# A change to a kernel

A Trainium2 kernel in raw Bass. Each change is traced through the code before it is run; then its result is given, and at the end why.

## The inputs

From the reference program:

~~~python
D_MODEL = 2048
BATCH = 1
SEQ = 256
DEPTH = 2
N_MEM = 256
EPS = 1e-6
N_EVEN = (DEPTH + 1) // 2
N_ODD = DEPTH // 2
SB_HEADS = 4
SB_HEAD_DIM = 256
SB_WIDTH = SB_HEADS * SB_HEAD_DIM
SB_BLOCK = 128
SB_MASK_VALUE = -1e4
POOL_WINDOWS = (2, 4, 8, 16)
POOL_GROUPS = len(POOL_WINDOWS)
POOL_WIDTH = D_MODEL - SB_WIDTH
POOL_GROUP_DIM = POOL_WIDTH // POOL_GROUPS
EVEN_IN = 3 * SB_WIDTH + POOL_WIDTH
GLA_HEADS = 4
GLA_KEY_DIM = D_MODEL // 2
GLA_VAL_DIM = D_MODEL
GLA_HK = GLA_KEY_DIM // GLA_HEADS
GLA_HV = GLA_VAL_DIM // GLA_HEADS
GLA_GATE_RANK = 16
GLA_GATE_NORMALIZER = 16.0
GLA_CHUNK = 64
ODD_IN = 2 * GLA_KEY_DIM + 2 * GLA_VAL_DIM + GLA_GATE_RANK
X_HEADS = 4
X_HEAD_DIM = D_MODEL // X_HEADS
D_FF = -(-8 * D_MODEL // (3 * 256)) * 256
kernel_name = "stickbreak_pool_gla_hybrid_trunk"
F32 = jnp.float32
_drawn_inputs = setup_inputs
def setup_inputs(seed: int = 0) -> dict:
    key = jax.random.key(seed)
    ks = jax.random.split(key, 20)
    def nrm(k, shape, fan_in):
        return jax.random.normal(k, shape, F32) * (fan_in ** -0.5)
    D = D_MODEL
    return {
        "x": jax.random.normal(ks[0], (BATCH, SEQ, D), F32),
        "mem": jax.random.normal(ks[1], (BATCH, N_MEM, D), F32),
        "norms": 1.0 + 0.1 * jax.random.normal(ks[2], (DEPTH, 6, D), F32),
        "mem_norm": 1.0 + 0.1 * jax.random.normal(ks[3], (D,), F32),
        "even_w_in": nrm(ks[4], (N_EVEN, D, EVEN_IN), D),
        "pool_w": nrm(ks[5], (N_EVEN, POOL_GROUPS, POOL_GROUP_DIM, POOL_GROUP_DIM), POOL_GROUP_DIM),
        "pool_scale": 1.0 + 0.1 * jax.random.normal(ks[6], (N_EVEN, POOL_WIDTH), F32),
        "even_w_out": nrm(ks[7], (N_EVEN, D, D), D),
        "odd_w_in": nrm(ks[8], (N_ODD, D, ODD_IN), D),
        "gla_gate_w": nrm(ks[9], (N_ODD, GLA_GATE_RANK, GLA_KEY_DIM), GLA_GATE_RANK),
        "gla_gate_b": 0.1 * jax.random.normal(ks[10], (N_ODD, GLA_KEY_DIM), F32),
        "gla_gnorm": 1.0 + 0.1 * jax.random.normal(ks[11], (N_ODD, GLA_HV), F32),
        "odd_w_out": nrm(ks[12], (N_ODD, GLA_VAL_DIM, D), GLA_VAL_DIM),
        "xattn_wq": nrm(ks[13], (DEPTH, D, D), D),
        "xattn_wk": nrm(ks[14], (DEPTH, D, D), D),
        "xattn_wv": nrm(ks[15], (DEPTH, D, D), D),
        "xattn_wo": nrm(ks[16], (DEPTH, D, D), D),
        "ffn_w_gate": nrm(ks[17], (DEPTH, D, D_FF), D),
        "ffn_w_up": nrm(ks[18], (DEPTH, D, D_FF), D),
        "ffn_w_down": nrm(ks[19], (DEPTH, D_FF, D), D_FF),
    }
def setup_inputs(seed=0):
    import zlib
    import numpy as np
    out = dict(_drawn_inputs(seed))
    spreads = {}
    factors = {}
    for name, (base, spread) in spreads.items():
        noise = np.random.default_rng([zlib.crc32(name.encode()), seed]).standard_normal(out[name].shape)
        drawn = base * np.exp(spread * noise) if base else spread * noise
        out[name] = __import__('jax').numpy.asarray(drawn.astype(out[name].dtype))
    for name, factor in factors.items():
        out[name] = (out[name] * factor).astype(out[name].dtype)
    return out
~~~

## The kernel

This version passes the check below. Parts that the changes do not touch are left out, as marked.

~~~python
from collections import namedtuple
from contextlib import ExitStack
import concourse.bass as bass
from concourse import mybir
F32 = mybir.dt.float32
F32R = mybir.dt.float32r
ALU = mybir.AluOpType
ACT = mybir.ActivationFunctionType
AX_X = mybir.AxisListType.X
P = 128
NB = 512
EPS = 1e-6
MASKED = -1e4
CHUNK = 2048
W_SLOTS = 4
HALF = CHUNK // 2
WIDE = 5
WORK = 4
# ... lines 19 to 21 left out
def build(nc, x, mem, norms, mem_norm, even_w_in, pool_w, pool_scale, even_w_out, odd_w_in, gate_w,
          gate_b, gnorm, odd_w_out, wq, wk, wv, wo, w_gate, w_up, w_down, out):
    T, D = x.shape
    MT = T // P
    KT = D // P
# ... lines 27 to 29 left out
    SBH, SBD = 4, 256
    SBW = SBH * SBD
    GH, GK, GV, CH = 4, 256, 512, 64
    NCH = T // CH
# ... lines 34 to 36 left out
    plan = {}
# ... lines 38 to 43 left out
        before = 4 * g - sum(1 for k in loaded_sums if k < g)
# ... lines 45 to 48 left out
    SECOND = (0, 1)
# ... lines 50 to 63 left out
        return st._replace(c=st.c + B_CHUNK, n=st.n + B_LOAD, g=st.g + 1)
    def stage(name, seven=(), rounds=0, sets=None, taken=True, uses=0):
        pl = plan[name] = dict(at, strips=[])
# ... lines 67 to 146 left out
        pl, k = (plan["gla_qk_end"], 0) if name == "gla_qk" and i else (plan[name], i)
# ... lines 148 to 156 left out
    with ExitStack() as ctx:
        cursor = [(nc.sbuf_base + 31) // 32 * 32]
        def place(name, shape, dt, offset):
            return nc.alloc_sbuf_tensor_at(name, [P] + shape, dt, offset=offset)
# ... lines 161 to 169 left out
        KB = 1024
# ... lines 171 to 178 left out
        stage_at = cursor[0]
        nat = sb("nat", [2, MT, NB])
        area = cursor[0]
        cursor[0] += 56 * KB
        pre_gain = place("pre_gain", [D], F32, stage_at)
        gain = place("gain", [D], F32, area + 48 * KB)
        gate_raw = place("gate_raw", [GH * GK], F32, area + 40 * KB)
        gate_st = place("gate_st", [GH * GK], F32R, area + 44 * KB)
        GATE_ROWS = 5 * RANK
        gw_raw = place("gw_raw", [KT, RANK], F32, area + 24 * KB)
        gw_hi = place("gw_hi", [KT, GATE_ROWS], F32R, area + 25 * KB)
        a_s = place("a_s", [T], F32, area + 30 * KB)
        a_st = place("a_st", [T], F32R, area + 31 * KB)
        gw_lo = place("gw_lo", [KT, GATE_ROWS], F32R, area + 32 * KB)
        rst_diag = place("rst_diag", [MT, P], F32, area + 37 * KB)
        rst_row = place("rst_row", [T], F32, area + 38 * KB)
        gnorm_sb = place("gnorm_sb", [GV], F32, area + 54 * KB)
        gla_e = place("gla_e", [8, NCH, CH], F32, stage_at)
        gla_sc = place("gla_sc", [GH, MT, T], F32, stage_at)
        memx = place("memx", [MT, D], F32, area + 16 * KB)
        y = place("y", [MT, D], F32, area)
        xg = place("xg", [MT, D], F32, area + 16 * KB)
        hx = place("hx", [MT, D], F32, area + 32 * KB)
        kx = place("kx", [KT, T], F32, area + 16 * KB)
        vx = place("vx", [MT, D], F32, area + 32 * KB)
        qx = place("qx", [KT, T], F32, area)
        px = place("px", [XH, MT, T], F32, area + 48 * KB)
        pxt = place("pxt", [XH, MT, T], F32, area + 16 * KB)
        qk = place("qk", [KT, T], F32, area)
        vu = place("vu", [MT, D], F32, area + 16 * KB)
        zs = place("zs", [SBH, 384], F32, area + 32 * KB)
        sp_t = place("sp_t", [SBH, 384], F32, area + 38 * KB)
        band = place("band", [4, MT, T], F32, area + 44 * KB)
        pooled = place("pooled", [8, T], F32, area)
        pw = place("pw", [4, 2, 256], F32, area + 8 * KB)
        gv = place("gv", [MT, D], F32, area + 16 * KB)
        gr = place("gr", [MT, D], F32, area + 32 * KB)
        qi = place("qi", [8, NCH, CH], F32, area + 32 * KB)
        ki = place("ki", [8, NCH, CH], F32, area + 40 * KB)
        gb = place("gb", [8, NCH, CH], F32, area + 48 * KB)
        qd = place("qd", [3, 8, CH], F32, area + 48 * KB)
        gate_u = place("gate_u", [8, T], F32, area + 32 * KB)
        mid = place("mid", [FT, T], F32, area)
        raw = place("raw", [MT, 2 * NB], F32, area)
        def left_of(i, m):
            return nat[:, 0, m, :] if i else raw[:, 0, m * NB:(m + 1) * NB]
        token_sums = {}
        for where, base, sum_at in (("x", xres_at, xres_at), ("v", area + 32 * KB, area + 32 * KB),
                                    ("kept", xres_at, area + 16 * KB)):
            token_sums[where] = (place(f"s_sum_{where}", [4, 4, P], F32, sum_at),
                                 place(f"s_hi_{where}", [4, 4, P], F32R, base + 8 * KB),
                                 place(f"s_lo_{where}", [4, 4, P], F32R, base))
        token_sums["second"] = (place("s_sum_second", [4, 4, P], F32, area + 48 * KB),
# ... lines 232 to 248 left out
        part = sb("part", [MT])
        rst_both = sb("rst_both", [2, MT])
        rst, rst_mem = rst_both[:, 0, :], rst_both[:, 1, :]
# ... lines 252 to 265 left out
        ps = ctx.enter_context(nc.psum_tensor("ps", [P, 8, NB], F32))
# ... lines 267 to 284 left out
        bank_free = [sem(f"bank_free{i}") for i in range(8)]
        work_full = [None] * WORK + [sem(f"work_full{i}") for i in range(WORK, 8)]
# ... lines 287 to 297 left out
        gnorm_in = sem("gnorm_in")
# ... lines 299 to 333 left out
        e_used = sem("e_used")
        sc_raw = sem("sc_raw")
# ... lines 336 to 350 left out
        def stepper(eng, s):
            n = [0]
            def then(ins):
                n[0] += 1
                ins.then_inc(s, 1)
                eng.wait_ge(s, n[0])
# ... lines 357 to 363 left out
        def last_quad(st, chunks=None):
# ... lines 365 to 375 left out
        def _(sp):
# ... lines 377 to 391 left out
            def strip(st, w0, col0, w1, col1):
# ... lines 393 to 395 left out
                for k, (q, s) in enumerate(order):
                    w, col = ((w0, col0), (w1, col1))[q]
                    load(st.n + k, cut(w, s)[:, :, col:col + NB])
            def strips(name, w, col0=0):
                for i, st in enumerate(plan[name]["strips"]):
                    col = col0 + i * 2 * NB
# ... lines 402 to 410 left out
            for l in range(LAYERS):
# ... lines 412 to 416 left out
                    strips("gla_qk", odd_w_in)
                    strips("gla_v", odd_w_in, 2 * GH * GK)
                    strips("gla_r", odd_w_in, 2 * GH * GK + GH * GV)
# ... lines 420 to 424 left out
                for i, st in enumerate(plan[f"down{l}"]["strips"]):
# ... lines 426 to 430 left out
                    for k, (q, s) in enumerate(order):
                        col = (2 * i + q) * NB
# ... lines 433 to 438 left out
        def _(pool):
            then = stepper(pool, pool_step)
            def load_gain(row):
                pool.dma_start(gain[:], row.partition_broadcast(P)).then_inc(gain_in, 16)
            def load_pre_gain(row):
                pool.dma_start(pre_gain[:], row.partition_broadcast(P)).then_inc(pre_gain_in, 16)
            then(nc.gpsimd.memset(ident[:], 0.0))
            nc.gpsimd.affine_select(out=ident[:], in_=ident[:], compare_op=ALU.not_equal, fill=1.0, base=0,
                                    pattern=[[-1, P]], channel_multiplier=1).then_inc(consts_done, 1)
# ... lines 448 to 450 left out
            nc.gpsimd.affine_select(out=tri[:], in_=ones[:], compare_op=ALU.is_ge, fill=0.0, base=0,
                                    pattern=[[-1, P]], channel_multiplier=1).then_inc(consts_done, 1)
# ... lines 453 to 472 left out
            def sum_f4(name, i, w, col0=0):
                st = strip_of(name, i)
                col = col0 + (2 * i + 1) * NB
                pool.wait_ge(add_done, added(st.g, "S"))
                pool.dma_start(wide[(st.n + B12) % WIDE][:].rearrange("p (k n) -> p k n", k=4),
                               w[NB:2 * NB, col:col + NB].rearrange("(k p) n -> p k n", p=P),
                               accum_op=ALU.add).then_inc(f4_in, 16)
# ... lines 480 to 483 left out
            pool.wait_ge(work_full[7], plan[f"mk{LAYERS - 1}"]["rf"] + 2)
# ... lines 485 to 492 left out
            base = 3 + 4 + (2 << 3) - 1
            pool.wait_ge(pool_step, base)
            nc.gpsimd.affine_select(out=band[:], in_=band[:], compare_op=ALU.is_ge, fill=0.0, base=0,
                                    pattern=[[0, 4], [-P, MT], [1, T]], channel_multiplier=-1)\
                .then_inc(pool_step, 1)
            pool.wait_ge(pool_step, base + 1)
            for g in range(4):
                nc.gpsimd.affine_select(out=band[:, g, :, :], in_=band[:, g, :, :], compare_op=ALU.is_ge,
                                        fill=0.0, base=(2 << g) - 1, pattern=[[P, MT], [-1, T]],
                                        channel_multiplier=1).then_inc(consts_done, 1)
            nc.gpsimd.memset(eps_later[:], EPS).then_inc(eps_done, 1)
            pool.wait_ge(eps_done, 1)
            nc.gpsimd.affine_select(out=eps_later[:], in_=eps_later[:], compare_op=ALU.is_gt, fill=1e30, base=0,
                                    pattern=[[0, 1]], channel_multiplier=1).then_inc(eps_done, 1)
            for part, n_q in ((slice(0, T), T), (slice(T, 384), P)):
                pool.wait_ge(z_done, SBH)
                nc.gpsimd.affine_select(out=zs[:, :, part], in_=zs[:, :, part], compare_op=ALU.is_gt,
                                        fill=MASKED, base=0, pattern=[[0, SBH], [1, n_q]],
                                        channel_multiplier=-1).then_inc(z_masked, 1)
# ... lines 512 to 515 left out
            for l in range(LAYERS):
                if l == 0:
                    load_pre_gain(norms[0, 2])
                    pool.wait_ge(w_used, sums_used("sb_vu", 1))
                    pool.dma_start(xres[:], x.rearrange("(m p) n -> p m n", p=P)).then_inc(x_again, 16)
                    pool.wait_ge(bank_free[7], plan["pool_map"]["r"] + 2)
                    load_gain(norms[0, 1])
# ... lines 523 to 531 stand in the diff
                        nc.gpsimd.affine_select(out=part, in_=part, compare_op=ALU.is_ge, fill=0.0, base=0,
                                                pattern=[[0, GH], [1, T - q0]], channel_multiplier=-1)\
                            .then_inc(sc_done, 1)
                    sum_f4("gla_r", 1, odd_w_in, 2 * GH * GK + GH * GV)
                    pool.wait_ge(osq_done, 1)
                    nc.gpsimd.tensor_tensor(orstd[:], ovar[:], half[:], ALU.pow).then_inc(oroot_done, 1)
                    pool.wait_ge(gnorm_used, 1)
                    load_gain(norms[1, 1])
                    load_pre_gain(norms[1, 2])
                    reload_x("gla_qk", sums_used("gla_r", 1))
                    pool.wait_ge(o_done, MT)
# ... lines 543 to 580 left out
        def _(act):
            then = stepper(act, act_step)
# ... lines 583 to 587 left out
            def hi(c, src):
                act.wait_ge(w_used, c + 1)
                nc.scalar.activation(w_hi[:, c % W_SLOTS, :], src, ACT.Copy).then_inc(hi_done, 2)
            def split(st, s):
                hi(st.c + s, landed(st.n + s))
            def split_halves(st, s, halves=range(2)):
# ... lines 594 to 600 left out
                for h in halves:
                    if c == 0 and h:
                        landed(0)
                    part = slice(h * HALF, (h + 1) * HALF)
                    nc.scalar.activation(w_hi[:, c % W_SLOTS, part], src[:, part], ACT.Copy).then_inc(hi_done, 1)
            nothing = lambda: None
            def lead(st, before_1=nothing, before_3=nothing, before_2=nothing):
                if st.g is None:
                    split(st, 0)
                    before_1()
                    split(st, 1)
                    split(st, 2)
                    before_3()
                    split(st, 3)
                    return
                hi(st.c, landed(st.n + B11))
                before_1()
                act.wait_ge(add_done, added(st.g, "S"))
                hi(st.c + 1, w_sum[:, (st.c + 1) % W_SLOTS, :])
                before_2()
                act.wait_ge(add_done, added(st.g, "F2"))
                hi(st.c + 2, wide[(st.n + B11) % WIDE][:])
                before_3()
                hi(st.c + 3, landed(st.n + B21))
# ... lines 625 to 633 left out
            def rest11(st, q_sb, p5_sb, reuse=(), before_5=nothing, before_9=nothing, scale=None, at_end=nothing,
                       before_8=nothing):
                c, g = st.c, st.g
                seven(st, q_sb, p5_sb, reuse, before_5, scale)
                split_wide = lambda j: hi(c + j, landed(st.n + j - 3))
                split_wide(7)
                before_8()
                snap_5(st)
                split_wide(8)
                before_9()
                split_wide(9)
                split_wide(10)
                at_end()
# ... lines 647 to 750 left out
            def natural(st, dst, col, nxt, before_5=nothing, before_1=nothing, before_9=nothing, at_end=nothing,
                        scale=None, before_3=nothing, before_7=nothing):
                left, right = slice(col, col + NB), slice(col + NB, col + 2 * NB)
                if st.g is None:
                    rest8(st, before_5, lambda: (take_m0(st, 0, dst[:, 0, left], scale)(), before_7()))
                    lead(nxt, before_1, take_m0(st, 1, dst[:, 0, right], scale))
                    return
                rest11(st, dst[:, 0, right], dst[:, 1, right], (), before_5, before_9, scale)
                at_end()
                lead(nxt, lambda: left_banks(st, (dst[:, 0, left], dst[:, 1, left]), scale=scale), before_3)
            banks_squared = [0]
            def square_banks(banks, m):
                for b, part in banks:
                    banks_squared[0] += 1
                    act.wait_ge(y_scaled, banks_squared[0])
                    bank = ps[:, b, :]
# ... lines 767 to 795 left out
            def output(name, st_next, nxt):
# ... lines 797 to 799 left out
                def take_right():
                    for m in range(MT):
# ... lines 802 to 805 left out
                        cols, bank = slice(NB, 2 * NB), ps[:, 2 + m, :]
# ... lines 807 to 828 left out
            def round_mem(b, halves):
                act.wait_ge(vec_done, 1)
                for j in range(2):
                    bank = WORK + 2 * (b % 2) + j
# ... lines 833 to 855 left out
            for l in range(LAYERS):
# ... lines 857 to 859 left out
                if l == 0:
                    take_k = transposed("mk0", kx, mv[0], before_9=x_square(0),
                                        at_end=x_square(1), scale=rst_mem, pre="mem_norm")
# ... lines 863 to 880 left out
            for l in range(LAYERS):
                if l == 0:
# ... lines 883 to 887 left out
                    def scores():
                        for h in range(SBH):
                            act.wait_ge(work_full[WORK + h], plan["sb_z"]["rf"] + 1)
# ... lines 891 to 893 left out
                            act.sem_inc(bank_free[WORK + h], 1)
# ... lines 895 to 906 left out
                    for b in (4, 6):
                        act.wait_ge(work_full[b], pl["rf"] + 1)
# ... lines 909 to 913 left out
                else:
                    def gate_rank():
                        act.wait_ge(gate_in, 16 * 4)
                        nc.scalar.activation(
                            gw_hi[:].rearrange("p k (r j) -> p k r j", j=RANK),
                            gw_raw[:].unsqueeze(2).broadcast_to([P, KT, 5, RANK]), ACT.Copy).then_inc(gw_done, 1)
                        nc.scalar.activation(gate_st[0:80, :], gate_raw[0:80, :], ACT.Copy).then_inc(gw_done, 1)
                    def root_row():
                        act.wait_ge(work_full[5], plan["gla_a"]["rf"] + 1)
                        nc.scalar.activation(rst_row[0:80, :], ps[0:80, 5, 0:T], ACT.Copy).then_inc(rst_turned, 1)
                        act.sem_inc(bank_free[5], 1)
                    def rank_hi():
                        act.wait_ge(a_done, 1)
                        nc.scalar.activation(a_st[0:80, :], a_s[0:80, :], ACT.Copy).then_inc(a_done, 1)
                    def gate_parts():
                        for t in range(8):
                            b, j = WORK + t // 2, t % 2
                            part = ps[:, b, j * T:(j + 1) * T]
                            act.wait_ge(work_full[b], plan["gla_g"]["rf"] + 1)
# ... lines 933 to 942 left out
                    v_strips, r_strips = plan["gla_v"]["strips"], plan["gla_r"]["strips"]
# ... lines 944 to 947 left out
                    def exp_chunks():
                        act.wait_ge(gate_done, 1)
                        then(nc.scalar.activation(qi[:], gla_e[:], ACT.Exp, scale=s16))
                        nc.scalar.activation(ki[:], gla_e[:], ACT.Exp, scale=-s16).then_inc(e_done, 1)
                    def exp_state():
                        act.wait_ge(e_used, 1)
                        nc.scalar.activation(gla_e[:], gla_e[:], ACT.Exp, scale=s16).then_inc(e_done, 1)
                        nc.scalar.activation(dec[:], gb[:, :, :, CH - 1], ACT.Exp, scale=s16).then_inc(e_done, 1)
                    def exp_query():
# ... lines 957 to 975 stand in the diff
                        nc.scalar.activation(gr[:, m, NB:2 * NB], gr[:, m, NB:2 * NB], ACT.Silu).then_inc(r_done, 1)
                    def square_heads(heads):
                        for h in heads:
                            for m in range(MT):
                                b = WORK + 2 * (h % 2) + m
# ... lines 981 to 985 left out
                    def silu_r(q, m):
                        if m == 0:
                            act.wait_ge(m0_done, r1.a + q + 1)
                        else:
                            act.wait_ge(w_used, r1.c + 9 + 2 * q + W_SLOTS)
                        col = (2 + q) * NB
                        nc.scalar.activation(gr[:, m, col:col + NB], ps[:, 2 * q + m, :], ACT.Silu,
                                             scale=by_token(rst, m)).then_inc(bank_free[2 * q + m], 1)
# ... lines 994 to 1008 left out
                def take_pt(h):
                    act.wait_ge(work_full[WORK + h], plan[f"x_pt{l}"]["rf"] + 1)
                    nc.scalar.activation(pxt[:, h, :, :], ps[:, WORK + h, :].rearrange("p (k t) -> p k t", t=T), ACT.Copy)\
                        .then_inc(bank_free[WORK + h], 1)
                for h in range(XH):
# ... lines 1014 to 1024 left out
                    act.sem_inc(bank_free[WORK + h], 1)
                take_pt(2)
                for g in range(8):
                    act.wait_ge(pv_done, 8 * l + g + 1)
                    nc.scalar.activation(act_hi[:, 2 * g:2 * g + 2, :], ps[:, g % 4, :].rearrange("p (k t) -> p k t", t=T),
                                         ACT.Copy).then_inc(hi_ev, 1)
# ... lines 1031 to 1047 left out
                def take_mid(i):
                    for b in range(WORK, 8):
                        act.wait_ge(work_full[b], pl["rf"] + i + 1)
# ... lines 1051 to 1061 left out
                def first_tiles():
                    act.wait_ge(w_used, sums_used(f"gu{l}", STRIPS - 1))
                    nc.scalar.activation(act_hi[:, 0:8, :], mid[:, 0:8, :], ACT.Copy).then_inc(mid_hi, 1)
# ... lines 1065 to 1082 left out
                def take_raw(q):
                    for m in range(MT):
# ... lines 1085 to 1088 left out
                        bank = ps[:, 2 * q + m, :]
# ... lines 1090 to 1143 left out
        def _(dve):
            then = stepper(dve, dve_step)
            def src_of(n):
                return wide[n % WIDE][:]
            def split(st, s, halves=None):
# ... lines 1149 to 1153 left out
                for h in halves:
                    part = slice(h * HALF, (h + 1) * HALF)
# ... lines 1156 to 1163 left out
            def add(out, a, b):
                nc.vector.tensor_tensor(out, a, b, ALU.add).then_inc(add_done, 1)
            def loaded(n):
                dve.wait_ge(wide_full[n % WIDE], 16 * (n // WIDE + 1))
            nothing = lambda: None
            def lead(st, before_1=nothing, before_3=nothing, before_2=nothing, second=nothing):
                if st.g is None:
                    split(st, 0)
                    before_1()
                    split(st, 1)
                    split(st, 2)
                    before_3()
                    split(st, 3)
                    return
                c, g = st.c, st.g
                b11, b12, b22, b21 = (src_of(st.n + k) for k in range(4))
                lo(c, b11)
                before_1()
                loaded(st.n + B11)
                loaded(st.n + B12)
                dve.wait_ge(w_used, c + 2)
                add(w_sum[:, (c + 1) % W_SLOTS, :], b11, b12)
                loaded(st.n + B22)
                dve.wait_ge(add_done, added(g, "S"))
                if g in loaded_sums:
                    add(b11, b22, w_sum[:, (c + 1) % W_SLOTS, :])
                else:
                    add(b12, b22, b12)
                    dve.wait_ge(add_done, added(g, "F4"))
                    add(b11, b12, b11)
                before_2()
                lo(c + 1, w_sum[:, (c + 1) % W_SLOTS, :])
                second()
                lo(c + 2, b11)
                before_3()
                lo(c + 3, b21)
# ... lines 1200 to 1207 left out
            def rest11(st, before_5=nothing, before_7=nothing, before_9=nothing):
                c, g = st.c, st.g
                b11, b12, b22, b21 = (src_of(st.n + k) for k in range(4))
                dve.wait_ge(add_done, added(g, "F2"))
                add(b21, b11, b21)
                lo(c + 4, b12)
                before_5()
                lo(c + 5, b22)
                lo(c + 6, b21)
                before_7()
                for j in range(7, SUMMED):
                    if j == 9:
                        before_9()
                    lo(c + j, src_of(st.n + j - 3))
            def snaps_to_banks(st, q_sb, p5_sb):
                dve.wait_ge(snap, 5 * st.g + 5)
                nc.vector.tensor_tensor(ps[:, 3, :], ps[:, 3, :], p5_sb, ALU.add).then_inc(snaps_added, 1)
                dve.wait_ge(w_used, st.c + 6 + W_SLOTS)
                nc.vector.tensor_tensor(ps[:, 2, :], ps[:, 2, :], q_sb, ALU.add).then_inc(snaps_added, 1)
            def right_banks(st, dsts, scale=None):
                dve.wait_ge(snap, 5 * st.g + 5)
                for m in range(MT):
                    if m == 0:
                        dve.wait_ge(m0_done, st.a + 2)
                    else:
                        dve.wait_ge(w_used, st.c + SUMMED + W_SLOTS)
                    bank = ps[:, 2 + m, :]
                    ins = nc.vector.tensor_tensor(dsts[m], bank, dsts[m], ALU.add) if scale is None else \
                        nc.vector.scalar_tensor_tensor(out=dsts[m], in0=bank, scalar=scale[:, m:m + 1],
                                                       in1=dsts[m], op0=ALU.mult, op1=ALU.add)
                    ins.then_inc(bank_free[2 + m], 1)
            def token_adds(name):
                s_sum = sums_of(name)[0]
                def first():
                    if name == "sb_qk":
                        dve.wait_ge(w_used, sums_used("mv1", 1))
                    if name[:5] == "x_out":
                        dve.wait_ge(x_kept, kept_count(name))
                    for t, (k, m) in enumerate(((0, 0), (4, 0), (4, 1), (0, 1))):
                        tiles = (slice(None), slice(k, k + 4), slice(m * P, (m + 1) * P))
                        ins = nc.vector.tensor_tensor(s_sum[:, t, :, :], act_hi[tiles].bitcast(F32),
                                                      act_lo[tiles].bitcast(F32), ALU.add)
# ... lines 1250 to 1289 left out
            def take_m1(st, q, dst, scale=None):
                def run():
                    dve.wait_ge(w_used, st.c + 4 * q + 4 + W_SLOTS)
                    src = ps[:, 2 * q + 1, :]
                    ins = nc.vector.tensor_copy(dst, src) if scale is None else \
                        nc.vector.tensor_scalar(dst, src, scale[:, 1:2], None, ALU.mult)
                    ins.then_inc(bank_free[2 * q + 1], 1)
                return run
# ... lines 1298 to 1322 left out
            def natural(st, dst, col, nxt, before_5=nothing, before_7=nothing, before_1=nothing, at_end=nothing,
                        scale=None, before_3=nothing):
                right = slice(col + NB, col + 2 * NB)
                if st.g is None:
                    rest8(st, before_5, take_m1(st, 0, dst[:, 1, col:col + NB], scale))
                    lead(nxt, before_1, take_m1(st, 1, dst[:, 1, right], scale))
                    at_end()
                    return
                rest11(st, before_5, before_7)
                lead(nxt, before_1, lambda: (before_3(), right_banks(st, (dst[:, 0, right], dst[:, 1, right]), scale)))
# ... lines 1333 to 1342 left out
            def h_update(m):
                nc.vector.scalar_tensor_tensor(out=hx[:, m, :], in0=hx[:, m, :], scalar=rstd[:, m:m + 1],
                                               in1=xg[:, m, :], op0=ALU.mult, op1=ALU.add).then_inc(h_done, 1)
            def x_update(m):
                nc.vector.scalar_tensor_tensor(out=xres[:, m, :], in0=y[:, m, :], scalar=rstd[:, m:m + 1],
                                               in1=xres[:, m, :], op0=ALU.mult, op1=ALU.add).then_inc(x_done, 1)
# ... lines 1349 to 1524 left out
            def rest_mem(b, halves):
                e0 = hi_ev_at["mem_norm"]
                for j in range(2):
                    bank = WORK + 2 * (b % 2) + j
# ... lines 1529 to 1562 left out
            for l in range(LAYERS):
                if l == 0:
# ... lines 1565 to 1567 left out
                    def band_less_one():
                        dve.wait_ge(consts_done, 8)
                        for k in range(MT):
                            part = band[:, :, k, k * P:(k + 1) * P]
                            nc.vector.tensor_tensor(part, part, ident[:].unsqueeze(1).broadcast_to([P, 4, P]),
                                                    ALU.subtract).then_inc(band_done, 1)
                    def soft_plus():
                        dve.wait_ge(l_done, 1)
                        nc.vector.scalar_tensor_tensor(out=sp_t[:], in0=zs[:], scalar=0.0, in1=sp_t[:],
                                                       op0=ALU.max, op1=ALU.add).then_inc(sp_done, 1)
                    natural(vu_strips[0], vu, 0, vu_strips[1], take_k, band_less_one, soft_plus)
                    def log_weights():
                        for h in range(SBH):
                            dve.wait_ge(work_full[WORK + h], plan["sb_sum"]["rf"] + 1)
# ... lines 1582 to 1584 left out
                            dve.sem_inc(bank_free[WORK + h], 1)
# ... lines 1586 to 1588 left out
                    for b in (5, 7):
                        dve.wait_ge(work_full[b], pl["rf"] + 1)
# ... lines 1591 to 1594 left out
                else:
# ... lines 1596 to 1609 left out
                    def rank_scaled():
                        dve.wait_ge(work_full[4], plan["gla_a"]["rf"] + 1)
# ... lines 1612 to 1614 left out
                        dve.sem_inc(bank_free[4], 1)
# ... lines 1616 to 1619 left out
                    v_strips, r_strips = plan["gla_v"]["strips"], plan["gla_r"]["strips"]
# ... lines 1621 to 1639 left out
                    qt = qk[:, 0:8, :].rearrange("p k t -> p (k t)")
                    kt_ = qk[:, 8:16, :].rearrange("p k t -> p (k t)")
                    flat = lambda tns: tns[:].rearrange("p k c t -> p (k c t)")
                    def state_gates():
                        dve.wait_ge(e_done, 1)
                        nc.vector.tensor_tensor(fours(gla_e), bc(CH - 1), fours(gb), ALU.subtract)\
                            .then_inc(e_used, 1)
                    def chunk_forms():
                        nc.vector.scalar_tensor_tensor(out=flat(qi), in0=flat(qi), scalar=GK ** -0.5, in1=qt,
                                                       op0=ALU.mult, op1=ALU.mult)
                        nc.vector.tensor_tensor(flat(ki), flat(ki), kt_, ALU.mult)
                    def state_keys():
                        dve.wait_ge(e_done, 3)
                        nc.vector.tensor_tensor(kt_, kt_, flat(gla_e), ALU.mult).then_inc(e_used, 1)
                    def state_queries():
                        dve.wait_ge(e_done, 4)
                        then(nc.vector.scalar_tensor_tensor(out=qt, in0=flat(gla_e), scalar=GK ** -0.5, in1=qt,
                                                            op0=ALU.mult, op1=ALU.mult))
                    def decayed_queries():
                        then(nc.vector.tensor_tensor(dec3[:].unsqueeze(2), dec[:, :, 1:2], dec[:, :, 2:3],
                                                     ALU.mult))
                        q4 = qk[:, 0:8, :].rearrange("p k (c t) -> p k c t", t=CH)
                        for j, (cq, d) in enumerate(((2, dec[:, :, 1:2]), (3, dec[:, :, 2:3]),
                                                     (3, dec3[:].unsqueeze(2)))):
                            ins = nc.vector.tensor_tensor(qd[:, j, :, :], q4[:, :, cq, :],
                                                          d.broadcast_to([P, 8, CH]), ALU.mult)
                        ins.then_inc(e_used, 1)
                    v0 = v_strips[0]
                    gate_sum()
# ... lines 1669 to 1680 stand in the diff
                            b = WORK + 2 * (h % 2) + m
                            dve.wait_ge(work_full[b], pl["rf"] + h // 2 + 1)
                            nc.vector.tensor_copy(y[:, m, h * GV:(h + 1) * GV], ps[:, b, :])\
                                .then_inc(o_copied, 1)
                    def head_roots():
                        for b in range(WORK, 8):
                            dve.wait_ge(bank_free[b], plan["gla_o"]["r"] + 3)
                        nc.vector.tensor_scalar(ovar[:], ossq[:], 1.0 / GV, EPS, ALU.mult, ALU.add)\
                            .then_inc(osq_done, 1)
                    def normed_heads():
                        dve.wait_ge(oroot_done, 1)
                        dve.wait_ge(gnorm_in, 16)
# ... lines 1693 to 1699 left out
                    def times_gate(m, q, cols):
                        dve.wait_ge(bank_free[2 * q + m], r1.u + 2)
# ... lines 1702 to 1704 left out
                    def last_gate(m):
                        times_gate(m, 1, slice(3 * NB, 4 * NB)).then_inc(o_done, 1)
# ... lines 1707 to 1724 left out
                def score_scales():
                    root_ready()
                    nc.vector.tensor_scalar(xs_scale, rst, XD ** -0.5, None, ALU.mult).then_inc(xs_ready, 1)
                    nc.vector.tensor_scalar(xs_less, rst, -XD ** -0.5, None, ALU.mult).then_inc(xs_ready, 1)
                take_q = transposed(f"xq{l}", qx, strip_of(f"x_out{l}"), late, second=score_scales)
                def largest(h):
                    dve.wait_ge(work_full[WORK + h], plan[f"x_s{l}"]["rf"] + 1)
# ... lines 1732 to 1741 left out
                def take_pt(h):
                    dve.wait_ge(work_full[WORK + h], plan[f"x_pt{l}"]["rf"] + 1)
# ... lines 1744 to 1770 left out
                def gather(i, taken=False):
                    if not taken:
                        right_banks(gu[i], (q_sb[:], p5_sb[:]))
                    dve.wait_ge(work_full[7], pl["rf"] + i)
# ... lines 1775 to 1903 left out
        def _(pe):
# ... lines 1905 to 1907 left out
            def mm(dst, lhs, rhs, start=True, stop=True, loose=False):
                return nc.tensor.matmul(dst, lhs, rhs, start=start, stop=stop, skip_group_check=loose)
# ... lines 1910 to 1913 left out
            def emptied(b, pl, k=0):
                pe.wait_ge(bank_free[b], pl["r"] + k + 1)
# ... lines 1916 to 1973 left out
            def strip11(st, name, after_0=None, after_3=None, after_9=None, after_6=None, after_7=None, at_end=None):
                c = st.c
                seven(st, name, after_0, after_3)
                if after_6 is not None:
                    after_6()
                if at_end is not None:
                    by_tile(st, SUMMED, [(8, None), (12, None)], added_by(name, 0), at_end)
                    return
                for j in range(7, SUMMED):
                    q, k = (j - 7) // 2, 8 + 4 * ((j - 7) % 2)
                    ins = product(c + j, tokens(k, 0), 2 * q)
                    if j % 2 == 0:
                        ins.then_inc(m0_done, 1)
                    product(c + j, tokens(k, 1), 2 * q + 1).then_inc(w_used, 1)
                    if j == 7 and after_7 is not None:
                        after_7()
                    if j == 9 and after_9 is not None:
                        after_9()
# ... lines 1992 to 2095 left out
            def transposed_mem(b):
                pe.wait_ge(mem_in[b], 16)
                for k in range(4):
                    bank = WORK + 2 * (b % 2) + k // 2
# ... lines 2100 to 2138 left out
            mm(ps[:, 4, 0:32], vec_rows[0:32, :], ident[0:32, 0:32]).then_inc(work_full[4], 1)
# ... lines 2140 to 2151 left out
            for l in range(LAYERS):
                if l == 0:
# ... lines 2154 to 2168 left out
                    for h in range(SBH):
# ... lines 2170 to 2174 left out
                        mm(ps[:, b, T:384], tri[:], sp_t[:, h, T:384]).then_inc(work_full[b], 1)
# ... lines 2176 to 2209 left out
                else:
# ... lines 2211 to 2226 left out
                    def gates():
# ... lines 2228 to 2230 left out
                        for b in range(WORK, 8):
                            emptied(b, pl)
                        for t in range(8):
                            b, j = WORK + t // 2, t % 2
                            ins = mm(ps[:, b, j * T:(j + 1) * T], gate_st[0:80, t * P:(t + 1) * P], a_st[0:80, :])
                            if j:
                                ins.then_inc(work_full[b], 1)
                    rest = transposed("gla_qk", "pre_mix1", "gla_qk", None, (rank, None, gates))
                    v0, v1 = plan["gla_v"]["strips"]
# ... lines 2240 to 2267 stand in the diff
                        for h in heads:
                            for m in range(MT):
                                b = WORK + 2 * (h % 2) + m
                                emptied(b, plan["gla_o"], h // 2)
                                for k in range(m + 1):
                                    ins = mm(ps[:, b, :], gla_sc[:, h, k, m * P:(m + 1) * P],
                                             gv[:, k, h * GV:(h + 1) * GV], k == 0, k == m)
                                ins.then_inc(work_full[b], 1)
                    outputs((0, 1))
                    turn_o = transposes("gla_t", o_done, 0, y)
                    strip11(r1, "gla_qk", after_0=lambda: outputs((2, 3)), at_end=turn_o)
                    opening("mix_out1", "gla_t", turn_o)
                def mixed(s):
                    if s > 1:
# ... lines 2282 to 2353 left out
                for i, st in enumerate(plan[f"down{l}"]["strips"]):
# ... lines 2355 to 2374 left out
                    first, other = (set_count(l, i, s) for s in SECOND)
# ... lines 2376 to 2419 left out
~~~

## The check

Each version is built for the chip and then run in the instruction-level simulator with its race detector on. The run must end, and the outputs must be finite and agree with the reference within bounds. A version can fail by a data race, a semaphore race, a deadlock, NaN or inf, wrong values, a read of memory that it has not written, or a refusal by the build. The simulator fills memory that was never written with NaN and refuses most reads of bytes that still belong to an earlier tile.

## Change 1, to the kernel above

~~~diff
--- before.py
+++ after.py
@@ -523,9 +523,9 @@
                 else:
                     sum_f4("gla_qk", 1, odd_w_in)
                     sum_f4("gla_v", 1, odd_w_in, 2 * GH * GK)
+                    sum_f4("gla_r", 0, odd_w_in, 2 * GH * GK + GH * GV)
                     pool.wait_ge(e_used, 3)
                     pool.dma_start(gnorm_sb[:], gnorm.partition_broadcast(P)).then_inc(gnorm_in, 16)
-                    sum_f4("gla_r", 0, odd_w_in, 2 * GH * GK + GH * GV)
                     pool.wait_ge(sc_raw, 2 * GH)
                     for t, q0 in ((0, 0), (1, P)):
                         part = gla_sc[:, :, t, q0:T]
@@ -957,19 +957,19 @@
                         act.wait_ge(e_used, 2)
                         nc.scalar.activation(gla_e[:], gb[:], ACT.Exp, scale=s16).then_inc(e_done, 1)
                     natural(v_strips[0], gv, 0, v_strips[1], take_k, exp_state, scale=rst, before_7=exp_chunks)
-                    natural(v_strips[1], gv, 2 * NB, r_strips[0], exp_query, scale=rst)
-                    pl = plan["gla_s"]
-                    act.wait_ge(e_used, 3)
-                    for h in range(GH):
-                        act.wait_ge(work_full[WORK + h], pl["rf"] + 1)
-                        nc.scalar.activation(gla_sc[:, h, 0, :], ps[:, WORK + h, 0:T], ACT.Copy)\
-                            .then_inc(sc_raw, 1)
-                        nc.scalar.activation(gla_sc[:, h, 1, P:T], ps[:, WORK + h, T + P:2 * T], ACT.Copy)\
-                            .then_inc(sc_raw, 1)
-                        act.wait_ge(sc_raw, 2 * h + 2)
-                        act.sem_inc(bank_free[WORK + h], 1)
+                    natural(v_strips[1], gv, 2 * NB, r_strips[0], at_end=exp_query, scale=rst)
+                    def take_scores():
+                        act.wait_ge(e_used, 3)
+                        for h in range(GH):
+                            act.wait_ge(work_full[WORK + h], plan["gla_s"]["rf"] + 1)
+                            nc.scalar.activation(gla_sc[:, h, 0, :], ps[:, WORK + h, 0:T], ACT.Copy)\
+                                .then_inc(sc_raw, 1)
+                            nc.scalar.activation(gla_sc[:, h, 1, P:T], ps[:, WORK + h, T + P:2 * T], ACT.Copy)\
+                                .then_inc(sc_raw, 1)
+                            act.wait_ge(sc_raw, 2 * h + 2)
+                            act.sem_inc(bank_free[WORK + h], 1)
                     r0, r1 = r_strips
-                    rest11(r0, gr[:, 0, NB:2 * NB], gr[:, 1, NB:2 * NB], scale=rst)
+                    rest11(r0, gr[:, 0, NB:2 * NB], gr[:, 1, NB:2 * NB], scale=rst, at_end=take_scores)
                     lead(r1, lambda: left_banks(r0, [gr[:, m, 0:NB] for m in range(MT)], ACT.Silu, scale=rst))
                     for m in range(MT):
                         act.wait_ge(bank_free[2 + m], r0.u + 2)
@@ -1669,12 +1669,12 @@
                     rest8(v0, lambda: (take_k(), scans(range(4))), take_m1(v0, 0, gv[:, 1, 0:NB], rst),
                           lambda: (scans(range(4, 8)), centred()))
                     state_gates()
-                    chunk_forms()
-                    lead(v_strips[1], state_keys, take_m1(v0, 1, gv[:, 1, NB:2 * NB], rst))
-                    natural(v_strips[1], gv, 2 * NB, r_strips[0],
-                            lambda: (state_queries(), decayed_queries()), scale=rst)
-                    r0, r1 = r_strips
-                    natural(r0, gr, 0, r1, scale=rst)
+                    v1, (r0, r1) = v_strips[1], r_strips
+                    lead(v1, nothing, take_m1(v0, 1, gv[:, 1, NB:2 * NB], rst))
+                    rest11(v1, nothing, chunk_forms, state_keys)
+                    lead(r0, nothing, lambda: right_banks(
+                        v1, (gv[:, 0, 3 * NB:], gv[:, 1, 3 * NB:]), rst))
+                    natural(r0, gr, 0, r1, state_queries, decayed_queries, scale=rst)
                     pl = plan["gla_o"]
                     for h in range(GH):
                         for m in range(MT):
@@ -2240,28 +2240,29 @@
                     quad(v0, 0, rest)
                     quad(v0, 1)
                     strip11(v1, "gla_qk")
-                    pl = plan["gla_s"]
-                    pe.wait_ge(e_used, 3)
-                    decayed = {(0, 2): 0, (1, 3): 1, (0, 3): 2}
-                    for h in range(GH):
-                        b = WORK + h
-                        emptied(b, pl)
-                        for ck in range(NCH):
-                            for cq in range(2 * (ck // 2), NCH):
-                                rows = slice(CH * (ck % 2), CH * (ck % 2 + 1))
-                                col = (ck // 2) * T + cq * CH
-                                for d in range(2):
-                                    t = 2 * h + d
-                                    if ck >= cq:
-                                        lhs, rhs = ki[:, t, ck, :], qi[:, t, cq, :]
-                                    else:
-                                        lhs = qk[:, 8 + t, ck * CH:(ck + 1) * CH]
-                                        rhs = qk[:, t, cq * CH:(cq + 1) * CH] if cq == ck + 1 else \
-                                            qd[:, decayed[ck, cq], t, :]
-                                    ins = mm(ps[rows, b, col:col + CH], lhs, rhs, d == 0, d == 1)
-                        ins.then_inc(work_full[b], 1)
+                    def chunk_scores():
+                        pl = plan["gla_s"]
+                        pe.wait_ge(e_used, 3)
+                        decayed = {(0, 2): 0, (1, 3): 1, (0, 3): 2}
+                        for h in range(GH):
+                            b = WORK + h
+                            emptied(b, pl)
+                            for ck in range(NCH):
+                                for cq in range(2 * (ck // 2), NCH):
+                                    rows = slice(CH * (ck % 2), CH * (ck % 2 + 1))
+                                    col = (ck // 2) * T + cq * CH
+                                    for d in range(2):
+                                        t = 2 * h + d
+                                        if ck >= cq:
+                                            lhs, rhs = ki[:, t, ck, :], qi[:, t, cq, :]
+                                        else:
+                                            lhs = qk[:, 8 + t, ck * CH:(ck + 1) * CH]
+                                            rhs = qk[:, t, cq * CH:(cq + 1) * CH] if cq == ck + 1 else \
+                                                qd[:, decayed[ck, cq], t, :]
+                                        ins = mm(ps[rows, b, col:col + CH], lhs, rhs, d == 0, d == 1)
+                            ins.then_inc(work_full[b], 1)
                     r0, r1 = plan["gla_r"]["strips"]
-                    strip11(r0, "gla_qk")
+                    strip11(r0, "gla_qk", after_7=chunk_scores)
                     pl = plan["gla_o"]
                     pe.wait_ge(sc_done, 2)
                     def outputs(heads):
~~~

### Trace

1. The hunks, in order.
 - Pool: `sum_f4("gla_r", 0, ...)` moves above `pool.wait_ge(e_used, 3)` and the `gnorm_sb` load. It touches `wide`, `add_done`, `f4_in`, `e_used`, `gnorm_in`.
 - ACT: `exp_query` moves from v1's `before_5` to its `at_end`. The copies from banks 4 to 7 into `gla_sc` become `take_scores`, run at the end of `rest11(r0, ...)`. Touched: `e_used`, `e_done`, `sc_raw`, `bank_free[4..7]`.
 - DVE: `chunk_forms` moves to v1's `before_7`, `state_keys` to v1's `before_9`, `state_queries` to r0's `before_5`, `decayed_queries` to r0's `before_7`. v1's `natural` is written out as `rest11` plus `lead`. Touched: `qi`, `ki`, `qk`, `gla_e`, `qd`, `dec`.
 - PE: the score matmuls become `chunk_scores`, run after product 7 of r0 instead of before r0. Touched: reads of `qi`, `ki`, `qk`, `qd`; banks 4 to 7.

2. r0's F4 sum feeds r0's product 4. Could Pool still hold it back behind `e_used` 3? That value now comes from `decayed_queries` inside r0, and the sum is issued before the wait, needing only `added(st.g, "S")` from DVE's `lead(r0)`. That lead runs before r0's `before_7`, so there is no cycle. The `gnorm_sb` load goes to area+54K..56K, the tail of `gb` (area+48K..56K), and still follows `e_used` 3. `exp_query` reads `gb`; its `e_done` 4 is awaited by `state_queries`, ahead of the third `e_used`. Closed.

3. The exponent chain.
 - `exp_chunks` (ACT, v0) gives `e_done` 1, after `then` has waited for `qi` and on completion of `ki`.
 - `state_gates` waits for 1 and gives `e_used` 1.
 - `exp_state` is positional in `before_1` of ACT's `natural(v_strips[0], ...)`, so it runs in `lead(v1)`. It waits for `e_used` 1 and gives `e_done` 2 and 3.
 - `state_keys` runs on DVE before `lo(c + 9)` of v1, waits for 3 and gives `e_used` 2.
 - `exp_query` runs on ACT after `split_wide(10)` of v1, waits for 2 and gives `e_done` 4.
 - `state_queries` (DVE, r0 before `lo(c + 5)`) waits for 4, and `decayed_queries` (before `lo(c + 7)`) gives `e_used` 3.
 Could ACT's `hi(c + 10)` in v1 depend on something after `state_keys`? It waits for `w_used >= c + 11`. The last product is awaited as `st.c + SUMMED + W_SLOTS` = c+15, so product j gives c+j+5, and c+11 is product 6. No cycle.

4. `chunk_scores` on PE. It follows product 7 of r0, which needs DVE's `lo(c + 7)`. That split comes after `decayed_queries`, so `e_used` 3 can be met. `emptied(b, plan["gla_s"])` waits for the preceding round in banks 4 to 7, taken well before. ACT must meanwhile reach `take_scores` after `hi(c + 10)`, which needs `w_used >= c + 11`, product 6, already issued before the scores. PE product 8 needs nothing from `take_scores`. No deadlock.

5. `gla_e` and `gla_sc` both start at `stage_at`, 8 KiB each. Could `take_scores` overwrite `gla_e` before `state_queries` reads it? It waits for `e_used` 3, which comes after `then(...)` on `state_queries`. Closed. In `qk`, `chunk_forms` reads `qt` and `kt_` before `state_keys` and `state_queries` overwrite them. `qd` at area+48K overlays `gb`, whose last reader is `exp_query`, awaited through `e_done` 4. Closed.

6. The lifetimes of `qi` and `ki` have grown: formerly PE read them before r0, now after product 7 of r0. What else lives there?
 - `gr` is `[MT, D]` at area+32K: 2 × 2048 × 4 = 16 KiB, so area+32K..48K.
 - `qi` is 8 × 4 × 64 × 4 = 8 KiB, so area+32K..40K, exactly `gr[:, 0, :]`.
 - `ki` is area+40K..48K, exactly `gr[:, 1, :]`.
 Each tile t takes 1 KiB. ACT's r0 call is `rest11(r0, gr[:, 0, NB:2 * NB], gr[:, 1, NB:2 * NB], scale=rst, at_end=take_scores)`. With NB = 512 the first slice is area+34K..36K, tiles t = 2 and 3 of `qi`; the second is area+42K..44K, tiles 2 and 3 of `ki`. With `t = 2 * h + d` these are both halves of head 1.

7. When are the slices written? `rest11` begins with `seven(st, q_sb, p5_sb, reuse, before_5, scale)`; the body of `seven` is left out. The printed DVE side shows what the buffers hold: `right_banks` waits for `snap` 5g+5 and then computes bank plus `dsts[m]` into `dsts[m]`, with the same two slices. They must therefore carry ACT snapshots beforehand. Later calls in `rest11` are `split_wide`, `snap_5(st)` and the hooks, none handed either slice, so the printed arguments place the writes in `seven`.

8. Could these writes still come after the score reads? ACT issues `seven` before `split_wide(7)`. PE's product 7 consumes chunk c+7, whose high half is exactly that split, and `if j == 7 and after_7 is not None: after_7()` comes behind that product. The Trainium skill's PSUM page says the ScalarE queue is strict FIFO. Program order puts the snapshots ahead of the c+7 split, and PE reads the scores only behind it. So head 1's `qi[:, 2:4]` and `ki[:, 2:4]` hold r0 snapshots when PE multiplies `ki[:, t, ck, :]` by `qi[:, t, cq, :]`. `reuse` is the default `()`, so no printed guard names these buffers.

9. Race or wrong values? `chunk_forms` wrote `qi` and `ki` before `lo(c + 7)` of v1; PE's product 7 of v1 consumed that split and raised `w_used`, which ACT passes at later splits, ahead of r0's snapshots. So DVE write, ACT write and PE read form a chain. The hidden wait forms leave some doubt on the ACT-to-PE edge, but the printed dependency of product 7 on `hi(c + 7)` supplies it. The clobber is ordered: finite product sums replace the scaled queries and keys.

10. Effect: for head 1 every pair with `ck >= cq` uses the overwritten tiles. Those include the diagonal chunks kept by the causal mask, so `gla_sc[:, 1]` is wrong for all tokens, as is head 1's output before its normalisation. Heads 0, 2 and 3 keep their data: r0's left banks go to `gr[:, m, 0:NB]`, over head 0's tiles, only in `lead(r1, ...)`, after `take_scores`, and the columns from `2 * NB` on, over the tiles of heads 2 and 3, are written only for r1, later still. No NaN source appears, since all bytes were written.

11. Forecast: the semaphore chain closes without a cycle, and `gla_e`, `gb`, `qd` and `qk` are guarded. The decisive fault is that r0's ACT snapshots land in `qi` and `ki` before the delayed scores read them. It holds on every schedule and gives finite wrong values; a race report at the same bytes is the lesser possibility.

Verdict before the run: it gives wrong values (chance of passing: 6 in 100).

### Result

The version read memory that it had not written, or went out of bounds.

~~~text
RuntimeError: Attempt to read data for sbuf tensor ki_94 (id: 51) accessed memory that's potentially conflicting with
  - gr_92 (line 160, 
~~~

## Why change 1 failed

Another version passed the same check. Against the failing version (the hunks that bear on the fault; one other is left out):

~~~diff
--- before.py
+++ after.py
@@ -192,9 +192,11 @@
         gw_lo = place("gw_lo", [KT, GATE_ROWS], F32R, area + 32 * KB)
         rst_diag = place("rst_diag", [MT, P], F32, area + 37 * KB)
         rst_row = place("rst_row", [T], F32, area + 38 * KB)
-        gnorm_sb = place("gnorm_sb", [GV], F32, area + 54 * KB)
+        gnorm_sb = place("gnorm_sb", [GV], F32, stage_at)
         gla_e = place("gla_e", [8, NCH, CH], F32, stage_at)
-        gla_sc = place("gla_sc", [GH, MT, T], F32, stage_at)
+        gla_sc = place("gla_sc", [GH, T + P], F32, area + 48 * KB)
+        r_q = place("r_q", [NB], F32, stage_at + 6 * KB)
+        r_p5 = place("r_p5", [NB], F32, area + 54 * KB)
         memx = place("memx", [MT, D], F32, area + 16 * KB)
         y = place("y", [MT, D], F32, area)
         xg = place("xg", [MT, D], F32, area + 16 * KB)
@@ -216,7 +218,7 @@
         qi = place("qi", [8, NCH, CH], F32, area + 32 * KB)
         ki = place("ki", [8, NCH, CH], F32, area + 40 * KB)
         gb = place("gb", [8, NCH, CH], F32, area + 48 * KB)
-        qd = place("qd", [3, 8, CH], F32, area + 48 * KB)
+        qd = place("qd", [3, 8, CH], F32, stage_at)
         gate_u = place("gate_u", [8, T], F32, area + 32 * KB)
         mid = place("mid", [FT, T], F32, area)
         raw = place("raw", [MT, 2 * NB], F32, area)
@@ -524,13 +526,12 @@
                     sum_f4("gla_qk", 1, odd_w_in)
                     sum_f4("gla_v", 1, odd_w_in, 2 * GH * GK)
                     sum_f4("gla_r", 0, odd_w_in, 2 * GH * GK + GH * GV)
-                    pool.wait_ge(e_used, 3)
+                    pool.wait_ge(sc_raw, 2 * GH)
                     pool.dma_start(gnorm_sb[:], gnorm.partition_broadcast(P)).then_inc(gnorm_in, 16)
-                    pool.wait_ge(sc_raw, 2 * GH)
-                    for t, q0 in ((0, 0), (1, P)):
-                        part = gla_sc[:, :, t, q0:T]
-                        nc.gpsimd.affine_select(out=part, in_=part, compare_op=ALU.is_ge, fill=0.0, base=0,
-                                                pattern=[[0, GH], [1, T - q0]], channel_multiplier=-1)\
+                    for part, n_q in ((slice(0, T), T), (slice(T, T + P), P)):
+                        nc.gpsimd.affine_select(out=gla_sc[:, :, part], in_=gla_sc[:, :, part],
+                                                compare_op=ALU.is_ge, fill=0.0, base=0,
+                                                pattern=[[0, GH], [1, n_q]], channel_multiplier=-1)\
                             .then_inc(sc_done, 1)
                     sum_f4("gla_r", 1, odd_w_in, 2 * GH * GK + GH * GV)
                     pool.wait_ge(osq_done, 1)
@@ -959,17 +960,17 @@
                     natural(v_strips[0], gv, 0, v_strips[1], take_k, exp_state, scale=rst, before_7=exp_chunks)
                     natural(v_strips[1], gv, 2 * NB, r_strips[0], at_end=exp_query, scale=rst)
                     def take_scores():
-                        act.wait_ge(e_used, 3)
+                        act.wait_ge(e_used, 4)
                         for h in range(GH):
                             act.wait_ge(work_full[WORK + h], plan["gla_s"]["rf"] + 1)
-                            nc.scalar.activation(gla_sc[:, h, 0, :], ps[:, WORK + h, 0:T], ACT.Copy)\
+                            nc.scalar.activation(gla_sc[:, h, 0:T], ps[:, WORK + h, 0:T], ACT.Copy)\
                                 .then_inc(sc_raw, 1)
-                            nc.scalar.activation(gla_sc[:, h, 1, P:T], ps[:, WORK + h, T + P:2 * T], ACT.Copy)\
+                            nc.scalar.activation(gla_sc[:, h, T:T + P], ps[:, WORK + h, T + P:2 * T], ACT.Copy)\
                                 .then_inc(sc_raw, 1)
                             act.wait_ge(sc_raw, 2 * h + 2)
                             act.sem_inc(bank_free[WORK + h], 1)
                     r0, r1 = r_strips
-                    rest11(r0, gr[:, 0, NB:2 * NB], gr[:, 1, NB:2 * NB], scale=rst, at_end=take_scores)
+                    rest11(r0, r_q[:], r_p5[:], ((e_used, 3),), scale=rst, at_end=take_scores)
                     lead(r1, lambda: left_banks(r0, [gr[:, m, 0:NB] for m in range(MT)], ACT.Silu, scale=rst))
                     for m in range(MT):
                         act.wait_ge(bank_free[2 + m], r0.u + 2)
@@ -1224,7 +1225,7 @@
                 nc.vector.tensor_tensor(ps[:, 3, :], ps[:, 3, :], p5_sb, ALU.add).then_inc(snaps_added, 1)
                 dve.wait_ge(w_used, st.c + 6 + W_SLOTS)
                 nc.vector.tensor_tensor(ps[:, 2, :], ps[:, 2, :], q_sb, ALU.add).then_inc(snaps_added, 1)
-            def right_banks(st, dsts, scale=None):
+            def right_banks(st, dsts, scale=None, snapped=None):
                 dve.wait_ge(snap, 5 * st.g + 5)
                 for m in range(MT):
                     if m == 0:
@@ -1232,9 +1233,10 @@
                     else:
                         dve.wait_ge(w_used, st.c + SUMMED + W_SLOTS)
                     bank = ps[:, 2 + m, :]
-                    ins = nc.vector.tensor_tensor(dsts[m], bank, dsts[m], ALU.add) if scale is None else \
+                    other = (dsts if snapped is None else snapped)[m]
+                    ins = nc.vector.tensor_tensor(dsts[m], bank, other, ALU.add) if scale is None else \
                         nc.vector.scalar_tensor_tensor(out=dsts[m], in0=bank, scalar=scale[:, m:m + 1],
-                                                       in1=dsts[m], op0=ALU.mult, op1=ALU.add)
+                                                       in1=other, op0=ALU.mult, op1=ALU.add)
                     ins.then_inc(bank_free[2 + m], 1)
             def token_adds(name):
                 s_sum = sums_of(name)[0]
@@ -1653,9 +1655,10 @@
                         nc.vector.tensor_tensor(kt_, kt_, flat(gla_e), ALU.mult).then_inc(e_used, 1)
                     def state_queries():
                         dve.wait_ge(e_done, 4)
-                        then(nc.vector.scalar_tensor_tensor(out=qt, in0=flat(gla_e), scalar=GK ** -0.5, in1=qt,
-                                                            op0=ALU.mult, op1=ALU.mult))
+                        nc.vector.scalar_tensor_tensor(out=qt, in0=flat(gla_e), scalar=GK ** -0.5, in1=qt,
+                                                       op0=ALU.mult, op1=ALU.mult).then_inc(e_used, 1)
                     def decayed_queries():
+                        dve.wait_ge(e_used, 3)
                         then(nc.vector.tensor_tensor(dec3[:].unsqueeze(2), dec[:, :, 1:2], dec[:, :, 2:3],
                                                      ALU.mult))
                         q4 = qk[:, 0:8, :].rearrange("p k (c t) -> p k c t", t=CH)
@@ -1674,7 +1677,9 @@
                     rest11(v1, nothing, chunk_forms, state_keys)
                     lead(r0, nothing, lambda: right_banks(
                         v1, (gv[:, 0, 3 * NB:], gv[:, 1, 3 * NB:]), rst))
-                    natural(r0, gr, 0, r1, state_queries, decayed_queries, scale=rst)
+                    rest11(r0, state_queries, decayed_queries)
+                    lead(r1, nothing, lambda: right_banks(r0, (gr[:, 0, NB:2 * NB], gr[:, 1, NB:2 * NB]), rst,
+                                                          (r_q[:], r_p5[:])))
                     pl = plan["gla_o"]
                     for h in range(GH):
                         for m in range(MT):
@@ -2242,7 +2247,7 @@
                     strip11(v1, "gla_qk")
                     def chunk_scores():
                         pl = plan["gla_s"]
-                        pe.wait_ge(e_used, 3)
+                        pe.wait_ge(e_used, 4)
                         decayed = {(0, 2): 0, (1, 3): 1, (0, 3): 2}
                         for h in range(GH):
                             b = WORK + h
~~~

The reported conflict is a read of `ki` over bytes now belonging to `gr`. `gr` fills area+32K..48K and `ki` area+40K..48K. ACT's `rest11(r0, gr[:, 0, NB:2 * NB], gr[:, 1, NB:2 * NB], ...)` places r0's snapshots at 34K..36K and 42K..44K, which are tiles 2 and 3 of `qi` and of `ki`. The change moves the score matmuls to `after_7=chunk_scores`, behind product 7, while ACT issues `seven` before `split_wide(7)`. So the snapshots land first. The refused read is likely head 1's `ki[:, t, ck, :]` with t = 2, since the message is cut before the reader. Before the change PE finished the scores ahead of `strip11(r0, "gla_qk")`.

The repair cures it. Snapshots go to `r_q` and `r_p5`, guarded by `((e_used, 3),)`, and DVE writes `gr` in `lead(r1)`, from banks that are complete only with products issued after the scores. `gla_sc`, `qd` and `gnorm_sb` move to make room.

The deciding rule comes from the task's checker rule and the message: bytes of another tensor may not be read as `ki`. A chip has no such check, but the code's order and ScalarE's FIFO queue in the Trainium skill's PSUM page give head 1 wrong scores there too (not run).

The trace in hindsight. Steps 6 to 8 found the real pair, addresses and order, and the numbers recount correctly. Step 9's account of the data, "The clobber is ordered: finite product sums replace the scaled queries and keys", is not contradicted. The forecast failed in step 11 and the verdict, which took it to mean finite wrong values as the result. It was assumed that the run would go on to a comparison with the reference. The only alternative weighed was a race.

The check states that the simulator "refuses most reads of bytes that still belong to an earlier tile". `place` gives `gr` and `ki` separate names over the same bytes, so a read through `ki` after a write through `gr` is that refused case, met at the first such matmul and well before any output exists. Step 10's "all bytes were written" rules out NaN but leaves the question of ownership open. Step 6 had already set out the overlap needed to see it.

To carry over. When a change delays the reads of a hand-placed buffer, list every tensor placed over its bytes and find which is written before the new read point. If the read goes through the old name after another name's write, this simulator in most cases refuses it before any values are compared.
